# A change to a kernel

A Trainium2 kernel in raw Bass. Each change is traced through the code before it is run; then its result is given, and at the end why.

## The inputs

From the reference program:

~~~python
D_MODEL = 2048
BATCH = 1
SEQ = 256
DEPTH = 1
DEC_BATCH = 8
DEC_SEQ = 4
PAST_LEN = 2048
PAGE_SIZE = 128
D_MIX = D_MODEL
D_ATTN = D_MIX // 2
D_SSM = D_MIX - D_ATTN
HEAD_DIM = 64
N_HEADS = D_ATTN // HEAD_DIM
N_KV_HEADS = N_HEADS // 4
REP = N_HEADS // N_KV_HEADS
D_KV = N_KV_HEADS * HEAD_DIM
ROT_DIM = HEAD_DIM // 4
ROPE_THETA = 500000.0
WINDOW = 128
Q_BLOCK = 128
SSM_CH = 16
N_SSM_GROUPS = D_SSM // SSM_CH
SSM_STATE = 64
PROJ_COLS = D_ATTN + 2 * D_KV + D_SSM
N_EXPERT_GROUPS = 4
EXPERTS_PER_GROUP = 8
N_EXPERTS = N_EXPERT_GROUPS * EXPERTS_PER_GROUP
D_EXPERT = D_MODEL // 4
TOP_K_IN_GROUP = 2
DEEPNORM_ALPHA = (2.0 * DEPTH) ** 0.25
DEEPNORM_BETA = (8.0 * DEPTH) ** -0.25
LN_EPS = 1e-5
kernel_name = 'hymba_s5_swa_sink_hiermoe_deepnorm_adaln_step'
~~~

The reference program's inputs, by name, type and shape:

~~~text
x_prompt: float32 [1, 256, 2048]
x_sample: float32 [8, 4, 2048]
cache_k_win: float32 [1, 8, 128, 4, 64]
cache_v_win: float32 [1, 8, 128, 4, 64]
state_ssm_re: float32 [1, 8, 64, 64]
state_ssm_im: float32 [1, 8, 64, 64]
c_prompt: float32 [1, 2048]
c_sample: float32 [8, 2048]
ada_w: float32 [1, 2048, 12288]
ada_b: float32 [1, 12288]
w_in: float32 [1, 2048, 2560]
attn_sinks: float32 [1, 16]
ssm_lambda_re: float32 [1, 64, 64]
ssm_lambda_im: float32 [1, 64, 64]
ssm_log_step: float32 [1, 64]
ssm_b_re: float32 [1, 64, 64, 16]
ssm_b_im: float32 [1, 64, 64, 16]
ssm_c_re: float32 [1, 64, 16, 64]
ssm_c_im: float32 [1, 64, 16, 64]
ssm_d: float32 [1, 1024]
ssm_glu_w: float32 [1, 1024, 1024]
ssm_glu_b: float32 [1, 1024]
attn_norm_g: float32 [1, 1024]
ssm_norm_g: float32 [1, 1024]
w_out: float32 [1, 2048, 2048]
ln1_g: float32 [1, 2048]
ln1_b: float32 [1, 2048]
router_group_w: float32 [1, 2048, 4]
router_group_b: float32 [1, 4]
router_expert_w: float32 [1, 2048, 32]
router_expert_b: float32 [1, 32]
exp_w_gate: float32 [1, 32, 2048, 512]
exp_w_up: float32 [1, 32, 2048, 512]
exp_w_down: float32 [1, 32, 512, 2048]
ln2_g: float32 [1, 2048]
ln2_b: float32 [1, 2048]
~~~

## The kernel

This version passes the check below. Parts that the changes do not touch are left out, as marked.

~~~python
from contextlib import ExitStack
import numpy as np
import concourse.bass as bass
from concourse import mybir
F32 = mybir.dt.float32
I32 = mybir.dt.int32
ALU = mybir.AluOpType
ACT = mybir.ActivationFunctionType
AX = mybir.AxisListType
P = 128
D = 2048
KD = D // P
SEQ, NB, DS = 256, 8, 4
NS = NB * DS
T = SEQ + NS
# ... lines 16 to 20 left out
G, CH, ST = 64, 16, 64
NP = G // 2
# ... lines 23 to 36 left out
QC = 4
NC = T // QC
NSC = NS // QC
# ... lines 40 to 45 left out
C_ID, C_ONE, C_IOTA, C_ROT, C_SEL, C_N = 0, 128, 256, 320, 368, 528
# ... lines 47 to 114 left out
SHARED = {
    "last_ps": ("ct_ps", 1),
    "zt_ps": ("co_ps", 1),
    "z_logits": ("state_ps", 1),
# ... lines 119 to 140 left out
    "sct_ready": ("ssmx_free", 8),
    "lgs_ready": ("sum4_ready", 1),
    "zl_ready": ("ab_ready", 16),
    "h2a_ps": ("xt_ps", 12),
    "xf_ps": ("gx_ps", 5),
    "dr_ready": ("gx_ready", 5),
    "h2a_ready": ("sp_ready", 9),
    "y_all": ("rms_ready", 1),
    "lg_read": ("scale2_one", 1),
# ... lines 150 to 156 stand in the diff
def spread(ap, n):
    return ap.unsqueeze(len(ap.shape)).to_broadcast(list(ap.shape) + [n])
def spread_mid(ap, n):
    return ap.unsqueeze(1).to_broadcast([ap.shape[0], n, ap.shape[1]])
def build(nc, a, o, scratch):
    plan = chunk_plan()
    first = {}
    for n, c in enumerate(plan):
# ... lines 165 to 171 left out
    with ExitStack() as ctx:
# ... lines 173 to 175 left out
        X = sb("X", [P, 3, D])
        H = sb("H", [P, 3, D])
        MT = sb("MT", [P, KD, T])
        MOD = sb("MOD", [P, 4, 512])
        GE = sb("GE", [P, 2, D])
        BC = sb("BC", [P, 4, 8, P])
# ... lines 182 to 185 left out
        HF = sb("HF", [P, 2, NP])
# ... lines 187 to 192 left out
        sden = sb("sden", [P, NB])
# ... lines 194 to 198 left out
        bank = ctx.enter_context(nc.psum_tensor("bank", [P, 8, 512], F32))
        ident = con[:, C_ID:C_ID + P]
        ones = con[:, C_ONE:C_ONE + P]
        later = ring[:, 6:12, :].rearrange("p a b -> p (a b)")
        Hf = H[:, :, :].rearrange("p a b -> p (a b)")
        Xf = X[:, :, :].rearrange("p a b -> p (a b)")
        MODf = MOD[:, :, :].rearrange("p a b -> p (a b)")
        GEf = GE[:, :, :].rearrange("p a b -> p (a b)")
        BCf = BC[:, :, :, :].rearrange("p a b c -> p (a b c)")
        co = Hf[:, 3616:3616 + 7 * NP].rearrange("p (i q) -> p i q", i=7)
        H0 = Hf[:, 3104:3616].rearrange("p (c b q) -> p c b q", c=2, b=NB)
        tab = later[:, 8192:12288].rearrange("p (c q t) -> p c q t", c=2, q=NP)
        KC = BCf[:, 0:2048].rearrange("p (b d) -> p b d", b=NB)
        VC = BCf[:, 2048:4096].rearrange("p (b d) -> p b d", b=NB)
        kcT = later[:, 10240:12288].rearrange("p (b g w) -> p b g w", b=NB, g=2)
        UT = Hf[:, 3840:6144].rearrange("p (m r j) -> p m r j", m=8, r=QC)
        qkv = Xf[:, 0:3 * QKV].rearrange("p (b n) -> p b n", b=3)
        Pb = [Xf[:, 4608:5632].rearrange("p (h w) -> p h w", h=4), BCf[:, 2560:3584].rearrange("p (h w) -> p h w", h=4)]
        QS = Xf[:, 5632:6144].rearrange("p (b g r) -> p b g r", b=NB, g=2)
        crow = GEf[0:NROW, 0:2048]
        mod01 = Hf[:, 3840:4864].rearrange("p (v n) -> p v n", v=2)
        abT = Hf[:, 6048:6080].rearrange("p (k v q) -> p k v q", k=4, v=2)
        sum9 = Hf[:, 3072:3104]
        modT = Hf[:, 4864:5152].rearrange("p (v k r) -> p v k r", v=2, k=KD)
        QT = GEf[:, 0:8 * T].rearrange("p (i t) -> p i t", i=8)
# ... lines 224 to 230 stand in the diff
        def S(name):
            name = SHARED[name][0] if name in SHARED else name
            if name not in sems:
                sems[name] = ctx.enter_context(nc.semaphore(name))
            return sems[name]
# ... lines 236 to 240 left out
            def tick(self, ins):
                self.n += 1
                ins.then_inc(self.s, 1)
            def settle(self, eng):
                eng.wait_ge(self.s, self.n)
        dve_chain, pool_chain = Chain(S("dve_self")), Chain(S("pool_self"))
# ... lines 247 to 250 left out
        def load_chunks(sp, begin, end):
            for n in range(begin, min(end, len(plan))):
# ... lines 253 to 259 left out
                elif kind == "adaq":
# ... lines 261 to 263 left out
                elif kind == "qkv":
                    dst, src = dst.rearrange("p (k n) -> p k n", k=4), win[k][:, :, 512 * v:512 * v + 512]
                elif kind == "glu":
# ... lines 267 to 301 left out
        def ln_scale(dst, src, b, n):
            return nc.vector.tensor_scalar(dst[0:n, b, :], src[0:n, b, :], st[0:n, b, 24:25], st[0:n, b, 28:29],
                                           ALU.subtract, ALU.mult)
        def load_expert_chunk(sp, e, j, live=None):
# ... lines 306 to 308 left out
            else:
                w = a["exp_w_down"][0].rearrange("e (p j) d -> e p (j d)", j=4)
                src = w[bass.ds(e, 1), :, D * (j - 8):D * (j - 8) + D]
# ... lines 312 to 319 stand in the diff
        pw = Hf[:, 5152:5408].rearrange("p (c k q) -> p c k q", c=2, k=QC)
        Gk = Hf[:, 5408:5664].rearrange("p (c k q) -> p c k q", c=2, k=QC)
        tq = Hf[:, 5664:6048].rearrange("p (i k q) -> p i k q", i=4, k=3)
        lam = later[0:NP, 10240:10496].rearrange("p (c n) -> p c n", c=2)
        lstep = later[0:NP, 10496:10498]
        dt2 = later[0:NP, 10498:10500]
        cw = later[0:NP, 8192:10240].rearrange("p (i n) -> p i n", i=16)
        srow = later[:, 10752:11264].rearrange("p (j c n) -> p j c n", j=2, c=2)
        vrow = later[0:32, 11264:11392]
        abrow = later[0:8, 11392:11904]
# ... lines 330 to 335 stand in the diff
        wide = MODf.rearrange("p (i n) -> p i n", i=2)
# ... lines 337 to 343 stand in the diff
        XAs = later[:, 4096:4608]
        GX, GXs = later[:, 6144:8192], later[:, 8192:8704]
        Ps = Hf[:, 0:1280].rearrange("p (b w) -> p b w", b=NB)
        PTc = Hf[:, 1280:2304].rearrange("p (b r) -> p b r", b=NB)
        PTn = Xf[0:NS, 4608:5632].rearrange("p (b r) -> p b r", b=NB)
        tmp = BCf[:, 0:1024].rearrange("p (i n) -> p i n", i=2)
        SP = BCf[:, 1024:1536]
        rs_row = Hf[0:1, 2704:2704 + SEQ + P]
        sq_out = BCf[:, 1536:1792]
        sum4 = BCf[:, 1792:1792 + NS]
        OS = BCf[:, 3584:4096].rearrange("p (b d) -> p b d", b=NB)
        att = qkv[:, :, 0:DA]
        UNITS = [(n, g) for n in range(2) for g in range(NKV)]
        X_BANK, Y_BANK = 3, 7
# ... lines 358 to 360 left out
        L = later
        g_q, b_q = L[:, 8704:9216], L[:, 9216:9728]
        dot, sq_junk, w_s = L[:, 9728:10752].rearrange("p (i n) -> p i n", i=2), L[:, 10752:11264], L[:, 11264:11776]
        R4 = BCf[:, 2048:2560]
        R4T = BCf[:, 1824:1888].rearrange("p (k r) -> p k r", k=KD)
        RW4 = BCf[0:4, 1888:1924]
        rw = BCf[:, 2560:2560 + 576].rearrange("p (k e) -> p k e", k=KD)
        rwg = BCf[:, 3136:3200].rearrange("p (k e) -> p k e", k=KD)
        rwe = BCf[:, 3200:3712].rearrange("p (k e) -> p k e", k=KD)
        rbias = BCf[:, 3712:3748]
        rc = BCf[:, 3748:3748 + R_LTS]
        Q4 = BCf[:, 3968:4096]
        LTS = MODf[:, 32:160]
        RT = Hf[:, 4608:4608 + 960].rearrange("p (i b e) -> p i b e", i=10, b=3)
        SC = Hf[:, 5568:5824].rearrange("p (b q r) -> p b q r", b=2, q=4)
        SCT = Hf[:, 5824:6080].rearrange("p (b t) -> p b t", b=2)
        zero72 = Hf[0:1, 5824:5896]
        SUM = Hf[:, 6080:6128].rearrange("p (b i q) -> p b i q", b=2, i=6)
        sm = Hf[:, 6128:6144]
        Ss, Shs = Xf[:, 4608:5120], Xf[:, 5120:5632]
        LG = Xf[:, 5632:5740].rearrange("p (b e) -> p b e", b=3)
        RK = Xf[:, 5740:5868].rearrange("p (b e) -> p b e", b=4)
        rsm = Xf[:, 5868:5964].rearrange("p (i b c) -> p i b c", i=8, b=3)
        xt = Xf[:, 5964:6092].rearrange("p (i e) -> p i e", i=4)
        xf = Xf[:, 6092:6092 + NBLK]
        xk = Hf[:, 4704:4704 + 160].rearrange("p (e k) -> p e k", k=5)
        kc = MODf[:, 0:16]
# ... lines 388 to 463 left out
        def moe_dve(dve, rows_done, go, count, xe, end_of, first_of, behind, both, product, lg, gm, m1, m2):
            V = nc.vector
            def select(it):
# ... lines 467 to 475 left out
                V.tensor_scalar(slot_f[:, :, :], slot_f[:, :, :], float(SLOTS), None, ALU.subtract)\
                 .then_inc(S("sel_ready"), 1)
                dve.wait_ge(S("sel_ready"), it + 1)
# ... lines 479 to 560 left out
            V.tensor_tensor(rsm[:, 1, :, :], lg, gm.to_broadcast([P, 3, NEG]), ALU.subtract).then_inc(S("lg_sub"), 1)
            V.tensor_tensor(m2, m2, m1, ALU.subtract).then_inc(S("lg_sub"), 1)
# ... lines 563 to 569 left out
            for b in range(3):
                for i in range(2):
                    V.tensor_scalar(DW[:, b, i, :], ident, cwt[:, b, i:i + 1], None, ALU.mult).then_inc(S("dw_ready"), 1)
# ... lines 573 to 582 left out
        def moe_act(act):
            def rows_out(it):
                act.wait_ge(S("ga_ps"), it + 1)
                nc.scalar.copy(XG[:, 0, :], bank[:, 0, :]).then_inc(S("rows_ready"), 1)
            def turned_out(it):
                act.wait_ge(S("turn_ps"), it + 1)
                nc.scalar.copy(xT[:, 0, :, :], bank[:, 0, :].rearrange("p (k s) -> p k s", k=4)).then_inc(S("xg_ready"), 1)
            def body(e):
# ... lines 591 to 594 left out
                nc.scalar.copy(aT, bank[:, 3, 0:256].rearrange("p (j s) -> p j s", j=4)).then_inc(S("at_ready"), 1)
# ... lines 596 to 598 left out
                nc.scalar.copy(YS[:, 0, :], bank[:, 4, :]).then_inc(S("ys_act"), 1)
# ... lines 600 to 612 left out
        def moe_pe(pe):
            def gather_first(it):
                pe.wait_ge(S("sel_ready"), it + 1)
# ... lines 616 to 641 left out
            def body(e):
                place = pe.value_load(rint[0:1, bass.ds(e + I_PLACE, 1)], min_val=0, max_val=E - 1)
                pe.wait_ge(S("xg_ready"), 2 * e + 2)
                for k in range(KD):
                    if k == 4:
                        pe.wait_ge(S("sel_ready"), e + 2)
# ... lines 648 to 750 left out
        def tail_act(act):
            for i in range(5):
                act.wait_ge(S("g2_ps"), i + 1)
                dst = G2[:, 512 * i:512 * i + 512] if i < 4 else G2s
                nc.scalar.copy(dst, bank[:, (6, 7, 2, 3, 6)[i], :]).then_inc(S("g2_ready"), 1)
# ... lines 756 to 769 left out
        def tail_dve(dve):
# ... lines 771 to 783 left out
            def moments(b):
# ... lines 785 to 789 left out
                V.scalar_tensor_tensor(out=m[:, 3:4], in0=m[:, 1:2], scalar=EPS, in1=m[:, 2:3],
                                       op0=ALU.add, op1=ALU.subtract).then_inc(S("ln_var"), 1)
            def norm(b):
# ... lines 793 to 795 left out
                for h in range(2):
                    c = slice(h * D // 2, (h + 1) * D // 2)
                    x = X[:, b, c]
                    go(V.scalar_tensor_tensor(out=x, in0=x, scalar=m[:, 0:1], in1=GE[:, 0, c], op0=ALU.subtract, op1=ALU.mult))
# ... lines 800 to 808 left out
            V.scalar_tensor_tensor(out=mq[:, 26:27], in0=mq[:, 25:26], scalar=EPS, in1=mq[:, 23:24],
                                   op0=ALU.add, op1=ALU.subtract).then_inc(S("ln_var"), 1)
# ... lines 811 to 815 left out
            go(V.scalar_tensor_tensor(out=xq, in0=xq, scalar=mq[:, 24:25], in1=g2_q, op0=ALU.subtract, op1=ALU.mult))
# ... lines 817 to 821 left out
        with nc.Block() as block:
            @block.sync
            def _(sp):
# ... lines 825 to 837 left out
                        sp.wait_ge(S("smp_sq"), since("smp_sq") + 2)
                    load_expert_chunk(sp, 0, j)
                for j in range(PRE_RING, RING):
                    sp.wait_ge(used, n_last + j - PRE_RING + 1)
                    load_expert_chunk(sp, 0, j)
                moe_sp(sp)
            def u_out(copy, m):
                src = bank[:, m, 0:T]
                copy(UT[:, m, :, NSC:NC], src[:, 0:SEQ].rearrange("p (j r) -> p r j", r=QC)).then_inc(S("u_ready"), 1)
                copy(UT[:, m, :, 0:NSC], src[:, SEQ:T].rearrange("p (j r) -> p r j", r=QC)).then_inc(S("u_ready"), 1)
            @block.gpsimd
            def _(pool):
                for i, s in ((0, "ssm_lambda_re"), (1, "ssm_lambda_im")):
                    pool.dma_start(lam[:, i, :], a[s][0].rearrange("(q h) n -> q (h n)", h=2)).then_inc(S("lam_in"), 16)
                pool.dma_start(lstep, a["ssm_log_step"][0].rearrange("(q h) -> q h", h=2)).then_inc(S("lam_in"), 16)
                for i, s in enumerate(("attn_norm_g", "ssm_norm_g", "ssm_glu_b", "ssm_d")):
# ... lines 854 to 856 left out
                pool_chain.tick(nc.gpsimd.memset(Cw[:, :, :, :], 0.0))
                pool_chain.settle(pool)
# ... lines 859 to 867 left out
                                           a[s][0].rearrange("(m q h) c n -> q h c m n", q=4, h=2)[q, h])\
                                .then_inc(S("c_in"), 16)
# ... lines 870 to 881 stand in the diff
                for g in range(NKV):
                    pool.dma_start(sinkc[32 * g:32 * g + 16, :],
                                   a["attn_sinks"][0, 4 * g:4 * g + 4].unsqueeze(1).to_broadcast([4, 4]).unsqueeze(2))\
                        .then_inc(S("sink_in"), 16)
                for i in range(2):
                    nc.gpsimd.memset(h_buf[:, i, :, :, NSC:NSC + 1], 0.0).then_inc(S("h0_ready"), 1)
                for m in range(8):
                    if m >= 2:
                        pool.wait_ge(S("y_out"), m - 1)
                    nc.gpsimd.tensor_copy(h_buf[:, m % 2, :, :, 0:NSC],
                                          H0[:, :, :, 4 * m:4 * m + 4].rearrange("p c b q -> p c q b"))\
                      .then_inc(S("h0_ready"), 1)
                pool.wait_ge(S("ssmx_ps"), 32)
# ... lines 895 to 911 left out
                for i, s in ((0, "k"), (1, "v")):
                    cache = (KC, VC)[i]
                    new = slice(DA + DKV * i, DA + DKV * i + DKV)
# ... lines 915 to 918 left out
                    for b in range(NB):
                        pool.dma_start(dst[WIN - DS:WIN, b, :], qkv[DS * b:DS * b + DS, 2, new]).then_inc(S("kv_out"), 16)
                pool.wait_ge(S("q_part_used"), 3)
                pool_chain.tick(nc.gpsimd.memset(QS[:, :, :, :], 0.0))
                pool_chain.settle(pool)
                pool.wait_ge(S("turned"), TURNS)
                for g in range(2):
                    for r in range(REP):
                        nc.gpsimd.tensor_copy(QS[:, :, g, 4 * r:4 * r + 4],
                                              QT[:, 4 * g + r, SEQ:T].rearrange("p (b t) -> p b t", b=NB))\
# ... lines 929 to 940 left out
                pool_chain.tick(nc.gpsimd.memset(R4, 0.0))
                pool_chain.settle(pool)
                for r, x in enumerate(("ln1_g", "ln1_b")):
# ... lines 944 to 950 left out
                pool.dma_start(GEf[:, 0:D], a["ln1_g"].to_broadcast([P, D])).then_inc(S("ln1_in"), 16)
                pool.dma_start(GEf[:, D:2 * D], a["ln1_b"].to_broadcast([P, D])).then_inc(S("ln1_in"), 16)
# ... lines 953 to 966 left out
            def _(act):
# ... lines 968 to 983 left out
                for i in range(12):
                    b, n = BLK[i // 4]
                    act.wait_ge(S("xt_ps"), i + 1)
                    nc.scalar.copy(MT[:, 4 * (i % 4):4 * (i % 4) + 4, P * b:P * b + n],
                                   bank[:, i % 4, 0:4 * n].rearrange("p (k t) -> p k t", k=4))\
                      .then_inc(S("xt_ready"), 1)
                def mod_in(j, v):
                    act.wait_ge(used, first[("adaq", j, 4 * v + 3)] + 1)
                    if j:
                        act.wait_ge(S("modt_ps"), j)
                    nc.scalar.copy(mod01[:, v, :].rearrange("p (k x) -> p k x", k=4),
# ... lines 995 to 1002 stand in the diff
                for i in range(4):
                    act.wait_ge(S("bct_ps"), i + 1)
                    c = i // 2
                    nc.scalar.mul(CT[:, c, 16 * (i % 2):16 * (i % 2) + 16, :],
                                  bank[:, i, :].rearrange("p (q n) -> p q n", q=16), -1.0 if c else 1.0)\
# ... lines 1008 to 1029 stand in the diff
                    if x:
                        act.wait_ge(S("q_part_used"), x)
                    for i in range(6):
# ... lines 1033 to 1038 left out
                            src = src.rearrange("p (g r d) -> p g r d", r=REP, g=2)
                        nc.scalar.copy(dst, src).then_inc(S("qkv_free"), 1)
                def turned(t, dst, src):
# ... lines 1042 to 1047 stand in the diff
                for b, n in BLK:
                    t = TURNS_KT + b
                    turned(t, KT[:, :, P * b:P * b + n],
# ... lines 1051 to 1060 left out
                nc.scalar.activation(Z[:, :, 0:SEQ].rearrange("p m (j r) -> p m r j", r=QC), UT[:, :, :, NSC:NC],
                                     ACT.Gelu_apprx_tanh).then_inc(S("z_ready"), 1)
                nc.scalar.activation(Z[:, :, SEQ:T].rearrange("p m (j r) -> p m r j", r=QC), UT[:, :, :, 0:NSC],
# ... lines 1064 to 1069 left out
                def glu_gate(m):
# ... lines 1071 to 1075 left out
                    nc.scalar.activation(gate[:, m, :], bank[:, 4 + m % 2, 0:T], ACT.Sigmoid, bias=vT[:, 16 + m:17 + m])\
# ... lines 1077 to 1086 left out
                for b in range(NB):
# ... lines 1088 to 1092 left out
                for i in range(4):
                    act.wait_ge(S("spt_ps"), i + 1)
                    dst = (PTc if i < 2 else PTn)[:, 4 * (i % 2):4 * (i % 2) + 4, :]
                    nc.scalar.copy(dst, bank[0:dst.shape[0], i, :].rearrange("p (b r) -> p b r", b=4))\
                      .then_inc(S("spt_ready"), 1)
                def parts_out(q):
# ... lines 1099 to 1104 left out
                    nc.scalar.copy(SP, bank[:, OUT_BANKS[q][2], :]).then_inc(S("parts_ready"), 1)
# ... lines 1106 to 1163 left out
                def copied(n, dst, src):
                    act.wait_ge(S("r4_ps"), n)
                    nc.scalar.copy(dst, src).then_inc(S("r4_out"), 1)
# ... lines 1167 to 1225 left out
            def _(dve):
# ... lines 1227 to 1272 left out
                dve_chain.tick(V.tensor_scalar(cw[:, A1, :], cw[:, AR, :], 1.0, None, ALU.subtract))
# ... lines 1274 to 1282 left out
                op(CI, T3, T1, ALU.subtract)
# ... lines 1284 to 1294 left out
                V.tensor_copy(co[:, :, :], bank[:, 7, 0:7 * NP].rearrange("p (i q) -> p i q", i=7))\
# ... lines 1296 to 1306 left out
                tt(pw[:, 0, 1, :], t0, t1, ALU.subtract), tt(pw[:, 1, 1, :], t2, t2, ALU.add)
                dve_chain.settle(dve)
                def power(dst, lo, hi, xr, xi):
# ... lines 1310 to 1315 left out
                    tt(dst[:, 0, lo:hi, :], w[0], w[1], ALU.subtract), tt(dst[:, 1, lo:hi, :], w[2], w[3], ALU.add)
# ... lines 1317 to 1320 left out
                for i in range(2):
                    cs, sn, mg = co[:, COS, :], co[:, SIN, :], co[:, MAG, :]
                    tt(t0, cs, cs, ALU.mult), tt(t1, sn, sn, ALU.mult), tt(t2, cs, sn, ALU.mult)
                    tt(mg, mg, mg, ALU.mult)
# ... lines 1325 to 1334 stand in the diff
                    for j, (g, x) in enumerate(((gr, 0), (gi, 1), (gr, 1), (gi, 0))):
                        tt(tmpB[:, j, :, :], g, Braw[:, x, :, :], ALU.mult)
# ... lines 1337 to 1345 stand in the diff
                    src = bank[:, 7, 0:8 * NROW].rearrange("p (v k r) -> p v k r", v=2, k=4)
                    dve.wait_ge(S("modt_ps"), j + 1)
                    dve_chain.tick(V.tensor_tensor(modT[:, 0, ks, :], src[:, 0, :, :], spread(abT[:, :, 0, j], NROW), ALU.add))
                    V.scalar_tensor_tensor(out=modT[:, 1, ks, :], in0=src[:, 1, :, :], scalar=1.0,
                                           in1=spread(abT[:, :, 1, j], NROW), op0=ALU.add, op1=ALU.add)\
                     .then_inc(S("modt_out"), 1)
                    dve.wait_ge(S("modt_out"), j + 1)
                    dve_chain.settle(dve)
                    smp = MT[:, ks, SEQ:T].rearrange("p k (b t) -> p k b t", b=NB)
                    dve_chain.tick(V.tensor_tensor(smp, smp, spread(modT[:, 1, ks, 1:NROW], DS), ALU.mult))
                    for k in range(4 * j, 4 * j + 4):
                        V.tensor_scalar(MT[:, k, 0:SEQ], MT[:, k, 0:SEQ], modT[:, 1, k, 0:1], modT[:, 0, k, 0:1],
# ... lines 1358 to 1371 stand in the diff
                        dve_chain.tick(i)
                    dve_chain.settle(dve)
                def ca_part(i, k):
                    a_r, a_i = spread(pw[:, 0, k, :], 2 * CH), spread(pw[:, 1, k, :], 2 * CH)
                    w = [wide[:, i, :].rearrange("p (q n) -> p q n", q=NP) for i in range(2)]
                    dr, di = CA[:, k, 0, :, :], CA[:, k, 1, :, :]
                    tt(dr, CT[:, 0, :, :], a_r, ALU.mult), tt(w[0], CT[:, 1, :, :], a_i, ALU.mult)
                    tt(di, CT[:, 1, :, :], a_r, ALU.mult), tt(w[1], CT[:, 0, :, :], a_i, ALU.mult)
                    dve_chain.settle(dve)
                    tt(dr, dr, w[0], ALU.add)
                    V.tensor_tensor(di, di, w[1], ALU.subtract).then_inc(S("ca_ready"), 1)
                    dve.wait_ge(S("ca_ready"), i + 1)
                    dve_chain.settle(dve)
# ... lines 1385 to 1391 left out
                while n < NPC:
                    pc, ps = spread(c[:, :, n - 1], n), spread(s[:, :, n - 1], n)
                    lo, hi = slice(0, n), slice(n, 2 * n)
                    w = [wide[:, i, 0:NP * n].rearrange("p (q n) -> p q n", q=NP) for i in range(2)]
# ... lines 1396 to 1398 left out
                    tt(c[:, :, hi], w[0], c[:, :, hi], ALU.subtract)
                    tt(s[:, :, hi], w[1], s[:, :, hi], ALU.add)
# ... lines 1401 to 1407 stand in the diff
                tt(w[2], H0[:, 1, :, :], a4r, ALU.mult), tt(w[3], H0[:, 0, :, :], a4i, ALU.mult)
                dve_chain.settle(dve)
# ... lines 1410 to 1417 stand in the diff
                        u_out(V.tensor_copy, m)
                def states(m):
                    q4 = slice(4 * m, 4 * m + 4)
                    cs, sn = tab[:, 0, q4, :], tab[:, 1, q4, :]
                    x = bank[:, X_BANK:X_BANK + 2, 0:4 * NC].rearrange("p h (l c j) -> p c h l j", l=2, c=2)
                    xr, xi = x[:, 0, :, :, NSC:NC], x[:, 1, :, :, NSC:NC]
                    def pairs(y):
                        return y.rearrange("p (h l) t -> p h l t", h=2)
                    dve.wait_ge(S("ssmx_ps"), 4 * m + 4)
# ... lines 1427 to 1429 left out
                    tt(hs[:, 0, :, :, :], hs[:, 0, :, :, :], x[:, 0, :, :, 0:NSC], ALU.add)
                    V.tensor_tensor(hs[:, 1, :, :, :], hs[:, 1, :, :, :], x[:, 1, :, :, 0:NSC], ALU.add)\
                     .then_inc(S("ssmx_free"), 1)
                    dve_chain.settle(dve)
                    tt(R[:, 0, :, :], R[:, 0, :, :], R[:, 1, :, :], ALU.add)
                    tt(R[:, 2, :, :], R[:, 2, :, :], R[:, 3, :, :], ALU.subtract)
# ... lines 1436 to 1449 left out
                    V.tensor_tensor(hb[:, 0, :, NSC + 1:], R[:, 0, :, :], R[:, 1, :, :], ALU.subtract)\
                     .then_inc(S("h_ready"), 1)
                    V.tensor_tensor(hb[:, 1, :, NSC + 1:], R[:, 2, :, :], R[:, 3, :, :], ALU.add).then_inc(S("h_ready"), 1)
                    dve.wait_ge(S("h_ready"), 2 * m + 2)
                    dve_chain.tick(V.tensor_copy(HF[:, :, q4], hb[:, :, :, NC]))
                def finish(m):
                    dve.wait_ge(S("y_out"), m + 1)
                    u = UT[:, m, :, :].rearrange("p r j -> p (r j)")
                    V.scalar_tensor_tensor(out=u, in0=u, scalar=vT[:, 24 + m:25 + m], in1=bank[:, Y_BANK, 0:T],
# ... lines 1459 to 1469 left out
                def rope(x):
                    lo, nh = ((DA, 4), (0, 8), (512, 8))[x]
                    dve.wait_ge(S("q_part_used"), x + 1)
                    for b, n in BLK:
# ... lines 1474 to 1481 left out
                        V.tensor_tensor(x1, w[0], w[1], ALU.subtract).then_inc(S("rope_ready"), 1)
# ... lines 1483 to 1539 left out
                V.tensor_tensor(sum4, sum4, ident[:, 96:128], ALU.add).then_inc(S("sum4_ready"), 1)
# ... lines 1541 to 1696 left out
                def moments(at, n, x):
# ... lines 1698 to 1700 left out
                    V.scalar_tensor_tensor(out=sm[:, at + 3:at + 4], in0=sm[:, at + 1:at + 2], scalar=EPS,
                                           in1=sm[:, at + 2:at + 3], op0=ALU.add, op1=ALU.subtract).then_inc(S("ms_ready"), 1)
# ... lines 1703 to 1726 left out
                stt(stf[:, 62:64], e_z2, EPS, v2(0), ALU.add, ALU.subtract).then_inc(S("ms_ready"), 1)
# ... lines 1728 to 1806 left out
                go(V.tensor_tensor(first_of, end_of, xe, ALU.subtract))
# ... lines 1808 to 1815 left out
            def _(pe):
                pe.wait_ge(S("con_in"), 16)
                pe.wait_ge(S("silu_c"), 1)
                for k in range(KD):
                    mm = pe.transpose(bank[:, 7, NROW * k:NROW * k + NROW], crow[:, k:D:KD], ident[0:NROW, 0:NROW])
                mm.then_inc(S("ct_ps"), 1)
                pe.wait_ge(S("ct_ready"), 1)
                def ada_quarter(j, v, i):
                    w = arrived(pe, first[("adaq", j, 4 * v + i)]).rearrange("p (k n) -> p k n", k=4)
                    if j and i == 0:
                        pe.wait_ge(S("mod01_in"), 2 * j - 1 + v)
# ... lines 1827 to 1830 left out
                def mod_turned(j):
                    pe.wait_ge(S("mod01_in"), 2 * j + 2)
# ... lines 1833 to 1840 left out
                def u_part(half, j):
                    pe.wait_ge(S("ht_ready"), 5 * j + 5)
                    w = arrived(pe, first[("qkv", 3 + half, j)]).rearrange("p (k n) -> p k n", k=4)
                    for m in range(4):
                        for k in range(4):
                            mm = pe.matmul(bank[:, 4 * half + m, 0:T], w[:, k, P * m:P * m + P], MT[:, 4 * j + k, :],
# ... lines 1847 to 1859 stand in the diff
                pe.wait_ge(S("vec_in"), 80)
                pe.transpose(bank[:, 7, 224:256], vrow, ident[0:32, 0:32])
                for k in range(4):
                    pe.transpose(bank[:, 7, 256 + 8 * k:264 + 8 * k], abrow[:, k:512:4], ident[0:8, 0:8])
                pe.wait_ge(S("cw_ready"), 1)
                for i in range(7):
                    mm = pe.transpose(bank[:, 7, NP * i:NP * i + NP], cw[:, i, :], ident[0:NP, 0:NP])
                mm.then_inc(S("co_ps"), 1)
                for i in range(12):
                    b, n = BLK[i // 4]
                    pe.wait_ge(S("xn_ready"), b + 1)
                    if i >= 4:
                        pe.wait_ge(S("xt_ready"), i - 3)
                    for k in range(4):
                        d = 512 * (i % 4) + k
                        mm = pe.transpose(bank[:, i % 4, n * k:n * k + n], X[0:n, b, d:d + 509:4], ident[0:n, 0:n])
                    mm.then_inc(S("xt_ps"), 1)
# ... lines 1877 to 1879 left out
                for c in range(2):
                    for j in range(2):
                        mm = pe.transpose(bank[:, 6, 256 * c + P * j:256 * c + P * j + P], srow[:, j, c, :], ident)
                mm.then_inc(S("state_ps"), 1)
                pe.wait_ge(S("co_ready"), 1)
                pe.wait_ge(S("c_in"), 16 * 16)
                pe.wait_ge(S("xt_ready"), 12)
                for i in range(4):
                    for m in range(4):
                        mm = pe.transpose(bank[:, i, P * m:P * m + P], Cw[:, i // 2, 4 * (i % 2) + m, :], ident)
# ... lines 1890 to 1905 left out
                mod_turned(3)
                u_part(0, 3)
                pe.wait_ge(S("bct_ready"), 20)
                for j in range(4):
                    u_part(1, j)
                pe.wait_ge(S("u_ready"), 16)
# ... lines 1912 to 1928 stand in the diff
                def taps(h):
                    if h:
                        pe.wait_ge(S("kt_ready"), h)
                    pe.wait_ge(S("ca_ready"), QC)
                    for m in range(4):
                        for k in range(2):
                            for c in range(2):
                                for q in range(4):
                                    p = 16 * h + 4 * m + q
                                    g = slice(32 * q, 32 * q + 32)
# ... lines 1939 to 1941 left out
                                    mm = pe.matmul(out, AB0[:, c, p, :], src, start=(c == 0), stop=(c == 1))
                    mm.then_inc(S("kt_ps"), 1)
                def ssm_out(m):
# ... lines 1945 to 1948 left out
                    for k in range(QC):
                        for q in range(4):
                            g = slice(32 * q, 32 * q + 32)
                            pe.matmul(bank[g, Y_BANK, NC * k:T], KT4[g, m, k, :],
                                      UT[g, m, 0:QC - k, :].rearrange("p r j -> p (r j)"), start=(k == 0), stop=False)
                    pe.wait_ge(S("h0_ready"), m + 3)
                    pe.wait_ge(S("h_ready"), 2 * m + 2)
                    for c in range(2):
                        for r in range(QC):
                            for q in range(4):
                                mm = pe.matmul(bank[32 * q:32 * q + 32, Y_BANK, NC * r:NC * r + NC],
                                               CA[:, r, c, 4 * m + q, :], h_buf[:, m % 2, c, q, 0:NC],
                                               start=False, stop=(c == 1 and r == QC - 1))
                    mm.then_inc(S("y_out"), 1)
                def turn(t, n, tiles):
                    if t >= 2:
                        pe.wait_ge(S("turned"), t - 1)
                    for x, src in enumerate(tiles):
                        m = src.shape[1]
                        mm = pe.transpose(bank[0:m, turn_bank(t), n * x:n * x + n], src, ident[0:n, 0:n])
# ... lines 1969 to 1973 left out
                for s in range(12):
# ... lines 1975 to 1996 left out
                    if s == 9:
                        pe.wait_ge(S("ssmx_free"), 8)
# ... lines 1999 to 2344 left out
~~~

## The check

Each version is built for the chip and then run in the instruction-level simulator with its race detector on. The run must end, and the outputs must be finite and agree with the reference within bounds. A version can fail by a data race, a semaphore race, a deadlock, NaN or inf, wrong values, a read of memory that it has not written, or a refusal by the build. The simulator fills memory that was never written with NaN and refuses most reads of bytes that still belong to an earlier tile.

## Change 1, to the kernel above

~~~diff
--- before.py
+++ after.py
@@ -150,7 +150,7 @@
     "xf_ready": ("q4_ready", 1),
     "rint_ready": ("msq_ready", 2),
     "slots_ready": ("sel_ready", 3),
-    "x_first": ("sel_ready", 4),
+    "u2_ready": ("xt_ready", 12),
 }
 def since(name):
     return SHARED[name][1]
@@ -224,7 +224,7 @@
         mask = GEf[:, 2304:2304 + M_N]
         PT = GEf[:, 2944:3968].rearrange("p (j h q) -> p j h q", j=2, h=4)
         KT = Hf[:, 3104:3680].rearrange("p (i t) -> p i t", i=2)
-        BT = [BC[:, :, :, :], GEf[:, :].rearrange("p (r m n) -> p r m n", r=QC, m=8)]
+        BT = [BCf.rearrange("p (q n) -> p q n", q=NP), GEf.rearrange("p (q n) -> p q n", q=NP)]
         CA = later[:, 0:8192].rearrange("p (k c q n) -> p k c q n", k=QC, c=2, q=NP)
         CT = Xf[:, 0:2048].rearrange("p (c q n) -> p c q n", c=2, q=NP)
         sems = {}
@@ -312,8 +312,7 @@
             sp.dma_start(ring[:, slot_of[j], :], src.rearrange("o p n -> (o p) n"),
                          cond=live).then_inc(landed[slot_of[j]], 16)
         AB0 = Xf[:, 2048:4096].rearrange("p (c q n) -> p c q n", c=2, q=NP)
-        ABk = later[:, 0:6144].rearrange("p (k c q n) -> p k c q n", k=3, c=2, q=NP)
-        AB = [AB0, ABk[:, 0, :, :, :], ABk[:, 1, :, :, :], ABk[:, 2, :, :, :]]
+        ABr = later[:, 0:8192].rearrange("p (c q r n) -> p c q r n", r=QC, c=2, q=NP)
         Cw = GEf[:, 2048:4096].rearrange("p (c m n) -> p c m n", c=2, m=8)
         tmpB = Hf[:, 0:2048].rearrange("p (i q n) -> p i q n", i=4, q=NP)
         Braw = Hf[:, 2048:3072].rearrange("p (c q n) -> p c q n", c=2, q=NP)
@@ -330,6 +329,8 @@
         MAG, COS, SIN, CR, CI, AR, AI, TH, RR, R2, T1, T2, T3, DEN, A1, KK = range(16)
         KT4 = Hf[:, 0:1024].rearrange("p (m k n) -> p m k n", m=8, k=QC)
         h_buf = Hf[:, 1024:1024 + 4 * QC * (NC + 1)].rearrange("p (b c q j) -> p b c q j", b=2, c=2, q=4)
+        U2 = [MODf[:, 1536 + NC * i:1536 + NC * i + NC] for i in range(7)] + [Hf[:, 2960:2960 + NC]]
+        U2 = [U2[0:4], U2[4:8]]
         HS = Hf[:, 2192:2704].rearrange("p (c b q) -> p c b q", c=2, b=NB)
         rope_w = Hf[:, 2704:2960].rearrange("p (i h d) -> p i h d", i=4, d=8)
         R = MODf.rearrange("p (i q t) -> p i q t", i=8, q=4)
@@ -337,7 +338,6 @@
         q_part = Xf[0:NS, 4608:6144].rearrange("p (j n) -> p j n", j=3)
         Z = later[:, 6144:8448].rearrange("p (m t) -> p m t", m=8)
         gate = Hf[:, 3840:6144].rearrange("p (m t) -> p m t", m=8)
-        zeros = Xf[:, 4096:4608]
         SR = later[:, 8448:8960].rearrange("p (c j n) -> p c j n", c=2, j=2)
         FR = later[0:64, 8960:9088]
         XA = [later[:, 0:2048], later[:, 2048:4096]]
@@ -870,12 +870,8 @@
                 for i, s in ((0, "state_ssm_re"), (1, "state_ssm_im")):
                     pool.dma_start(srow[:, :, i, :], a[s][0].rearrange("(j b) (q h) n -> (b q) j (h n)", j=2, h=2))\
                         .then_inc(S("state_in"), 16)
-                nc.gpsimd.memset(ABk[:, :, :, :, :], 0.0).then_inc(S("ab_clear"), 1)
-                pool.wait_ge(S("xt_ps"), 12)
-                nc.gpsimd.memset(AB0[:, :, :, :], 0.0).then_inc(S("ab_clear"), 1)
+                nc.gpsimd.memset(later[:, 0:8192], 0.0).then_inc(S("ab_clear"), 1)
                 pool.wait_ge(used, first[("qkv", 4, 0)] + 1)
-                pool_chain.tick(nc.gpsimd.memset(zeros, 0.0))
-                pool_chain.settle(pool)
                 pool.dma_start(sink[:, :], a["attn_sinks"].to_broadcast([P, NH])).then_inc(S("sink_in"), 16)
                 pool_chain.tick(nc.gpsimd.memset(sinkc[:, :], 0.0))
                 pool_chain.settle(pool)
@@ -995,8 +991,8 @@
                                    bank[:, 4 + v, :].rearrange("p (x k) -> p k x", k=4)).then_inc(S("mod01_in"), 1)
                 def b_out(i):
                     act.wait_ge(S("bct_ps"), i + 5)
-                    r, c, m = i // 4, i // 2 % 2, 4 * (i % 2)
-                    nc.scalar.copy(BT[c][:, r, m:m + 4, :], bank[:, 6, :].rearrange("p (m n) -> p m n", m=4))\
+                    m, c = i // 2, i % 2
+                    nc.scalar.copy(BT[c][:, 4 * m:4 * m + 4, :], bank[:, 6, :].rearrange("p (m n) -> p m n", m=4))\
                       .then_inc(S("bct_ready"), 1)
                 mod_in(0, 0)
                 mod_in(0, 1)
@@ -1008,22 +1004,39 @@
                       .then_inc(S("bct_ready"), 1)
                 mod_in(1, 0)
                 mod_in(1, 1)
+                act.wait_ge(S("ab_ready"), 16)
+                nc.scalar.copy(AB0, ABr[:, :, :, 3, :]).then_inc(S("ab_clear"), 1)
                 for i in range(15):
                     b_out(i)
                     if i % 4 == 3:
                         mod_in(2 + i // 8, i // 4 % 2)
                 mod_in(3, 1)
                 b_out(15)
+                def u_by_taps(m):
+                    if m >= 2:
+                        act.wait_ge(S("ssmx_ps"), 4 * m - 4)
+                    for q in range(4):
+                        for r in range(QC):
+                            mm = nc.scalar.copy(U2[m % 2][q][32 * r:32 * r + 32, :], UT[32 * q:32 * q + 32, m, r, :])
+                    mm.then_inc(S("u2_ready"), 1)
                 act.wait_ge(S("ca_ready"), QC)
                 for half in range(2):
                     act.wait_ge(used, first[("qkv", 3 + half, 3)] + 1)
                     for m in (4 * half, 4 * half + 2):
                         u_out(nc.scalar.copy, m)
+                    if half == 0:
+                        act.wait_ge(S("u_ready"), 8)
+                        u_by_taps(0)
+                        u_by_taps(1)
+                u_by_taps(2)
                 for i in range(2):
                     act.wait_ge(S("kt_ps"), i + 1)
                     nc.scalar.copy(KT4[:, 4 * i:4 * i + 4, :, :],
                                    bank[:, Y_BANK, :].rearrange("p (m k n) -> p m k n", m=4, k=QC))\
                       .then_inc(S("kt_ready"), 1)
+                act.wait_ge(S("u_ready"), 16)
+                for m in range(3, 6):
+                    u_by_taps(m)
                 def qkv_out(x):
                     c = QKV_ORDER[x]
                     act.wait_ge(used, first[("qkv", c, 3)] + 1)
@@ -1042,6 +1055,8 @@
                     act.wait_ge(S("turn_a"), t + 1)
                     nc.scalar.copy(dst, src).then_inc(S("turned"), 1)
                 qkv_out(0)
+                u_by_taps(6)
+                u_by_taps(7)
                 qkv_out(1)
                 act.wait_ge(S("h_ready"), 16)
                 act.wait_ge(S("h0_ready"), 10)
@@ -1325,10 +1340,8 @@
                     dve_chain.settle(dve)
                     tt(cs, t0, t1, ALU.subtract), tt(sn, t2, t2, ALU.add)
                     dve_chain.settle(dve)
-                dve.wait_ge(S("state_ps"), 1)
-                dve_chain.tick(V.tensor_copy(H0, bank[:, 6, :].rearrange("p (c b q) -> p c b q", c=2, b=NB)))
                 def ab_part(i, k):
-                    dve.wait_ge(S("ab_clear"), 2 if k == 0 else 1)
+                    dve.wait_ge(S("ab_clear"), 1)
                     if i:
                         dve.wait_ge(S("ab_ready"), 4 * i)
                     gr, gi = spread(Gk[:, 0, k, :], CH), spread(Gk[:, 1, k, :], CH)
@@ -1337,9 +1350,9 @@
                     dve_chain.settle(dve)
                     for h in range(2):
                         r, c = slice(64 * h, 64 * h + 64), slice(16 * h, 16 * h + 16)
-                        V.tensor_tensor(AB[k][r, 0, :, c], tmpB[r, 0, :, :], tmpB[r, 1, :, :], ALU.subtract)\
+                        V.tensor_tensor(ABr[r, 0, :, 3 - k, c], tmpB[r, 0, :, :], tmpB[r, 1, :, :], ALU.subtract)\
                          .then_inc(S("ab_ready"), 1)
-                        V.tensor_tensor(AB[k][r, 1, :, c], tmpB[r, 2, :, :], tmpB[r, 3, :, :], ALU.add)\
+                        V.tensor_tensor(ABr[r, 1, :, 3 - k, c], tmpB[r, 2, :, :], tmpB[r, 3, :, :], ALU.add)\
                          .then_inc(S("ab_ready"), 1)
                 def h_quarter(j):
                     ks = slice(4 * j, 4 * j + 4)
@@ -1358,14 +1371,16 @@
                                         ALU.mult, ALU.add).then_inc(S("ht_ready"), 1)
                     dve_chain.settle(dve)
                     V.tensor_tensor(smp, smp, spread(modT[:, 0, ks, 1:NROW], DS), ALU.add).then_inc(S("ht_ready"), 1)
-                dve.wait_ge(S("xt_ready"), 12)
-                h_quarter(0)
                 dve.wait_ge(S("b_in"), 64)
                 ab_part(0, 3)
                 ab_part(1, 2)
-                h_quarter(1)
+                dve.wait_ge(S("state_ps"), 1)
+                dve_chain.tick(V.tensor_copy(H0, bank[:, 6, :].rearrange("p (c b q) -> p c b q", c=2, b=NB)))
+                dve.wait_ge(S("xt_ready"), 12)
+                h_quarter(0)
                 ab_part(2, 1)
                 ab_part(3, 0)
+                h_quarter(1)
                 h_quarter(2)
                 def go(*ins):
                     for i in ins:
@@ -1401,7 +1416,6 @@
                     dve_chain.settle(dve)
                     n *= 2
                 h_quarter(3)
-                ca_part(0, 3)
                 a4r, a4i = spread_mid(co[:, CR, :], NB), spread_mid(co[:, CI, :], NB)
                 w = [R[:, i, :, :].rearrange("p q t -> p (q t)").rearrange("p (b q) -> p b q", b=NB) for i in range(4)]
                 tt(w[0], H0[:, 0, :, :], a4r, ALU.mult), tt(w[1], H0[:, 1, :, :], a4i, ALU.mult)
@@ -1410,8 +1424,9 @@
                 tt(HS[:, 0, :, :], w[0], w[1], ALU.subtract), tt(HS[:, 1, :, :], w[2], w[3], ALU.add)
                 dve_chain.settle(dve)
                 dve.wait_ge(S("bct_ps"), 20)
-                for k in range(3):
-                    ca_part(k + 1, k)
+                dve.wait_ge(S("ab_clear"), 2)
+                for i, k in enumerate((3, 0, 1, 2)):
+                    ca_part(i, k)
                 for half in range(2):
                     dve.wait_ge(used, first[("qkv", 3 + half, 3)] + 1)
                     for m in (4 * half + 1, 4 * half + 3):
@@ -1847,13 +1862,11 @@
                                            start=(j == 0 and k == 0), stop=(j == 3 and k == 3))
                     mm.then_inc(used, 1)
                 def b_turned(i):
-                    r, c = i // 4, i // 2 % 2
-                    pe.wait_ge(S("ab_ready"), 4 * r + 4)
+                    m, c = i // 2, i % 2
+                    pe.wait_ge(S("ab_ready"), 16)
                     pe.wait_ge(S("bct_ready"), i + 4)
-                    for m in range(4):
-                        mt = 4 * (i % 2) + m
-                        mm = pe.transpose(bank[:, 6, P * m:P * m + P],
-                                          AB[3 - r][:, c, 4 * mt:4 * mt + 4, :].rearrange("p q n -> p (q n)"), ident)
+                    for q in range(4):
+                        mm = pe.transpose(bank[:, 6, P * q:P * q + P], ABr[:, c, 4 * m + q, :, :].rearrange("p r n -> p (r n)"), ident)
                     mm.then_inc(S("bct_ps"), 1)
                 for i in range(4):
                     ada_quarter(0, 0, i)
@@ -1912,17 +1925,17 @@
                 def ssm_in(m, l):
                     if l:
                         pe.wait_ge(S("ssmx_ps"), 4 * m + 2)
-                    elif m:
-                        pe.wait_ge(S("ssmx_free"), m)
-                    for c in range(2):
-                        for r in range(QC):
-                            for q in (l, 2 + l):
-                                g = slice(32 * q, 32 * q + 32)
-                                x = NC * (2 * l + c)
-                                mm = pe.matmul(bank[:, X_BANK + q // 2, x:x + NC], BT[c][g, r, m, :], UT[g, m, r, :],
-                                               start=(r == 0), stop=(r == QC - 1))
-                                if c == 1 and r == QC - 1:
-                                    mm.then_inc(S("ssmx_ps"), 1)
+                    else:
+                        pe.wait_ge(S("u2_ready"), since("u2_ready") + m + 1)
+                        if m:
+                            pe.wait_ge(S("ssmx_free"), m)
+                    for q in (l, 2 + l):
+                        for c in range(2):
+                            x = NC * (2 * l + c)
+                            mm = pe.matmul(bank[:, X_BANK + q // 2, x:x + NC], BT[c][:, 4 * m + q, :], U2[m % 2][q],
+                                           start=True, stop=True)
+                            if c == 1:
+                                mm.then_inc(S("ssmx_ps"), 1)
                 def ada_ssm(s, part):
                     for v, k in ADA_SSM[s][2 * part:2 * part + 2]:
                         ada_step(pe, v, k, 3 + v)
~~~

### Trace

1. Hunks in order.
 - SHARED: `x_first` goes; `u2_ready` becomes `xt_ready` from count 12.
 - `BT` is relaid as two [128, 32, 128] views of BCf and GEf.
 - `ABk`/`AB` become `ABr`, later[0:8192], (c q r n).
 - `U2` is new: seven 72-column pieces at MODf 1536:2040 and one at Hf 2960:3032.
 - `zeros` goes.
 - Pool: one memset of later[0:8192]; the AB0 memset, the `xt_ps` wait and the zeros memset go.
 - ACT `b_out`: new i order.
 - ACT: copy of AB0 from `ABr`, `u_by_taps` and a new `u_ready` 8 wait; calls of `u_by_taps` placed among kt and qkv copies.
 - DVE: the H0 copy moves, `ab_part` writes `ABr`, h_quarter order changes, all four `ca_part` calls come after `bct_ps` 20 and a new wait, `ab_clear` 2.
 - PE: `b_turned` and `ssm_in` use the new layout.

2. Tap algebra. The old stationary for tap r was `AB[3 - r]`. `ab_part(i, k)` now writes index 3 - k, so index r holds k = 3 - r, the same data. `b_turned(i)` has m = i//2, c = i%2 and transposes `ABr[:, c, 4*m+q]` as [128, (r n) = 128]. i=0 is m=0,c=0; i=7 is m=3,c=1; i=15 is m=7,c=1. `b_out` stores to `BT[c][:, 4m:4m+4, :]`, 4*128 = 512 columns, one bank. U2[q] row 32r+n holds UT row 32q+n of tap r. One 128-deep product replaces four 32-deep ones; the sums agree.

3. ssm_in counts. For each l there are two q and one increment each at c == 1, so 2 per l and 4 per m. `4 * m + 2` and the consumer's `4 * m + 4` still fit. Operands are 128-partition SBUF, 72 columns into a PSUM bank, and each has start and stop; disjoint columns x = 72*(2l+c) end at 288. A second start clears bits, not data, as the Trainium skill states for PSUM, and nothing accumulates. This closes.

4. Who owns later[0:8192] over time? Pool clears it and `ab_part` waits `ab_clear` 1. CA overlays the same bytes. `ca_part` now follows `bct_ps` 20 (4 + 16 increments, each after four transposes) and `ab_clear` 2, the ACT copy of AB0. Both readers of ABr are done before CA is written. An early user of 6144:8192 in a left-out line cannot be excluded.

5. AB0 lies in Xf 2048:4096. The removed Pool wait protected X. ACT passed `xt_ps` 12 in its own loop before this copy, so the X transposes are done. The source is complete at `ab_ready` 16, on which ACT waits. `ab_clear` 1 can only be Pool's, since ACT's increment follows `ab_ready` 16, itself behind `ab_clear` 1. This closes.

6. H0 copy moved after two `ab_part` calls. Bank 6 is overwritten by `b_turned(0)`, now behind `ab_ready` 16; the H0 copy is earlier on DVE than the increments 9 to 16. DVE `h_quarter(0)` needs `modt_ps` 1, which needs ACT's `mod_in(0, *)`, before ACT's new `ab_ready` wait. No cycle appears in the printed lines.

7. U2 memory. `ca_part` scratch `wide` covers all of MODf; ACT enters `u_by_taps` only after `ca_ready` 4, whose last increment is the last reader of w[1]. Hf 2960:3032 was Braw, read by `ab_part`, finished. h_buf ends at 2192, HS at 2704, rope_w at 2960. R rows 6 and 7 overlap the MODf pieces; `states` prints rows 0 to 3 only, and the rest is left out.

8. Shared `xt_ready`. ACT gives 12, then 8 more, all from one engine in order. DVE's and PE's waits for 12 precede `ca_ready` 4 and so the thirteenth. The reuse rule `ssmx_ps >= 4m - 4` frees slot m % 2 after ssm_in(m-2): m=2 gives 4, m=7 gives 24. That is right. Whether PE reaches ssm_in(0) before `taps(1)` waits for `kt_ready`, which now comes after `u_by_taps(2)`, depends on left-out lines.

9. The new wait `act.wait_ge(S("u_ready"), 8)` at half 0. Who increments `u_ready`? Both engines: each `u_out` gives 2. ACT half 0 (m=0, 2) gives 4; DVE half 0 (m=1, 3) gives 4; DVE half 1 (m=5, 7) gives 4 more; ACT half 1 lies after the wait. The intended set is 4 + 4 = 8. Can DVE's half 1 add before ACT's four complete?

10. DVE half 1 is gated only by `dve.wait_ge(used, first[("qkv", 3 + half, 3)] + 1)`, that is by PE's `u_part(1, 3)`. `u_part` waits on `ht_ready` and the chunk's arrival, and writes banks 4 to 7, while half 0 sits in 0 to 3. Ahead of it stands `pe.wait_ge(S("bct_ready"), 20)`, met by ACT's `b_out(15)`, before ACT's u copies. PE waits `u_ready` 16 only afterwards. So nothing printed makes DVE's m=5 and m=7 copies wait for ACT's m=0 and m=2.

11. The timing makes this real. PE can finish `u_part(1, *)` while DVE runs four `ca_part` calls. ACT starts at `ca_ready` 4, just as DVE starts m=1. DVE goes straight from m=3 to m=5 once `used` is met. The count 8 can be DVE 4 + ACT 4, DVE 6 + ACT 2, or DVE 8 + ACT 0. DVE's own m=1, m=3 are in every mix, since ACT offers at most 4. ACT's m=0 copy is not: with DVE 8 the wait passes without it.

12. What does `u_by_taps(0)` read next? `UT[32*q:..., 0, r, :]`, written by ACT's own m=0 copies a few instructions before. Is queue order enough? The Trainium skill calls ACT's queue strict FIFO, but its VectorE page warns that same-engine order does not make a read after write safe and cites a ScalarE accumulator output read stale. The wait was the guard, and different increments can meet it. The older wait for 16 took the whole total, so no mix existed. `u_by_taps(2)` reads ACT's m=2, but it first waits for `ssmx_ps` 4, which PE gives only after its own wait for `u_ready` 16.

13. Remaining places. The last copy alone increments `u2_ready`; ACT is FIFO and `ca_ready` covers its dr write likewise by its last instruction, so this is lesser. Quadrant shifts 32q to 32r start on legal partitions. A left-out use of `zeros` would stop the build; none is printed.

14. Ranking. The `u_ready` 8 wait is reachable by increments from two engines with nothing ordering DVE's half 1 after it. The detector should report that before any value is compared, and it holds in any schedule since it is a lack of order. An unseen wait on the chunk loads, or the unseen PE order at `taps`, could alter this. The forecast is a semaphore race on `u_ready`.

Verdict before the run: it fails with a semaphore race (chance of passing: 17 in 100).

### Result

The version failed with a semaphore race.

~~~text
SemaphoreRace: DVE (I-1903) increments semaphore 181:u_ready from 8 to 9 and is not ordered after Activation (I-930)'s wait for it >= 8, which can be met by Activation (I-925) (incremented it to 1), Activation (I-926) (incremented it to 3), Activation (I-927) (incremented it to 5), Activation (I-928) (incremented it to 7) and also by Activation (I-925) (incremented it to 1), Activation (I-926) (incremented it to 3), Activation (I-927) (incremented it to 5) and this update: on hardware the wait may pass after either.
~~~

## Trying a fix

Steps 9 to 11 found it. I-925 to I-928 are the half-0 DVE copies; I-1903, raising 8 to 9, is DVE's m=5 copy. DVE's half 1 must follow ACT's wait; the count from `u_by_taps(0)` orders it without a new semaphore.

~~~diff
--- before.py
+++ after.py
@@ -1430,4 +1430,6 @@
                 for half in range(2):
                     dve.wait_ge(used, first[("qkv", 3 + half, 3)] + 1)
+                    if half:
+                        dve.wait_ge(S("u2_ready"), since("u2_ready") + 1)
                     for m in (4 * half + 1, 4 * half + 3):
                         u_out(V.tensor_copy, m)
~~~

ACT gives `u2_ready` its first count after the wait for 8, so DVE's m=5 and m=7 increments come after that wait. `u_by_taps(0)` needs only half-0 copies, so no cycle appears. Count 13 of `xt_ready` is ACT's alone. The risk left is a second fault: PE's unseen order of `ssm_in(0)` and `taps(1)`, or a left-out user of the `U2` bytes. Passing looks somewhat more likely than not. Chance of passing: 62 in 100.

The patched version passed the check.

The run confirms that the reported race is gone and that no other stopped the check; the patched version was not run on a chip. "I-925 to I-928 are the half-0 DVE copies" is false: the message names them as Activation's. The patch cures the fault but over-orders, holding m=5 and m=7 until `u_by_taps(0)` ends. Dropping the wait for 8 and calling `u_by_taps(0)`, `u_by_taps(1)` and `u_by_taps(2)` after a wait for the full 16 should also remove this race, giving up their early start; that was not run.

## Why change 1 failed

With increments of 1 each, as here, a wait for part of a total is safe if each increment it did not count comes after the wait, or after the increments it counted. This is the rule that the race detector applies, and the message names an increment that breaks it. Before the change the one printed `u_ready` wait, PE's, took the whole 16. Harm on a chip is unclear: the copy left out in the reported mix is likely m=2's second, unread by `u_by_taps(0)` and `u_by_taps(1)`.

The trace in hindsight. The forecast was right. Steps 9 and 10 decided it: 4 + 4 against a DVE half 1 that only `used` holds back.

Step 11 is false in "DVE 4 + ACT 4, DVE 6 + ACT 2, or DVE 8 + ACT 0": the two copies of a `u_out` increment singly, so DVE 5 + ACT 3 and DVE 7 + ACT 1 belong too, and 5 + 3 is the reported one.

Steps 4, 7, 8 and 14 left doubts on left-out lines: early users of later[6144:8192], R rows 6 and 7, and the PE order at `taps(1)`. The patched version keeps those placements and passed in the simulator. Step 12's stale read of m=0 was never reported by a run.

To carry over. When a change adds a wait for part of a semaphore's total, check that every increment the wait does not count is ordered after the wait, or after the increments it counts; if one is not, another mix may meet the count, as it does here with increments of 1 each. Two engines that raise the same semaphore are the usual place to look.
